# A change to a kernel

A Trainium2 kernel in Tile. Each change is traced through the code before it is run; then its result is given, and at the end why.

## The inputs

From the reference program:

~~~python
D_MODEL = 1024
BATCH = 1
SEQ = 256
DEPTH = 2
HEAD_DIM = 64
ROT_DIM = HEAD_DIM // 4
ROPE_THETA = 500000.0
NORM_EPS = 1e-6
NEG_INF = -1e30
MOBA_HEADS = 8
MOBA_BLOCK = 256
MOBA_TOPK = 3
MOBA_Q_CHUNK = 32
NSA_HEADS = 8
NSA_KV_HEADS = 2
NSA_GROUP = NSA_HEADS // NSA_KV_HEADS
NSA_CMP_LEN = 32
NSA_CMP_STRIDE = 16
NSA_CMP_HIDDEN = 256
NSA_SEL_BLOCK = 64
NSA_SEL_TOPK = 16
NSA_WINDOW = 512
NSA_Q_CHUNK = 32
NSA_FORCE = 1e4
DIFF_HEADS = 8
DIFF_QK_DIM = HEAD_DIM
DIFF_V_DIM = 2 * HEAD_DIM
DIFF_Q_CHUNK = 128
FFN_HIDDEN = -(-8 * D_MODEL // (3 * 256)) * 256
MOBA_W = MOBA_HEADS * HEAD_DIM
NSA_Q_W = NSA_HEADS * HEAD_DIM
NSA_KV_W = 3 * 2 * NSA_KV_HEADS * HEAD_DIM
NSA_GATE_W = 3 * NSA_HEADS
SPARSE_IN = 3 * MOBA_W + NSA_Q_W + NSA_KV_W + NSA_GATE_W
SPARSE_SPLITS = [MOBA_W, 2 * MOBA_W, 3 * MOBA_W, 3 * MOBA_W + NSA_Q_W, 3 * MOBA_W + NSA_Q_W + NSA_KV_W]
SPARSE_OUT = MOBA_W + NSA_Q_W
DIFF_OUT = DIFF_HEADS * DIFF_V_DIM
~~~

The reference program's inputs, by name, type and shape:

~~~text
x: float32 [1, 256, 1024]
c: float32 [1, 1024]
positions: int32 [1, 256]
ada_w: float32 [2, 1024, 6144]
ada_b: float32 [2, 6144]
attn_norm: float32 [2, 1024]
ffn_norm: float32 [2, 1024]
ffn_w_gate: float32 [2, 1024, 2816]
ffn_w_up: float32 [2, 1024, 2816]
ffn_w_down: float32 [2, 2816, 1024]
sp_w_in: float32 [1, 1024, 2840]
sp_w_out: float32 [1, 1024, 1024]
moba_q_norm: float32 [1, 64]
moba_k_norm: float32 [1, 64]
nsa_q_norm: float32 [1, 64]
nsa_k_norm: float32 [1, 3, 64]
nsa_cmp_pos: float32 [1, 2, 32, 64]
nsa_cmp_w1: float32 [1, 2, 32, 64, 256]
nsa_cmp_w2: float32 [1, 2, 256, 64]
diff_w_in: float32 [1, 1024, 3072]
diff_w_out: float32 [1, 1024, 1024]
diff_q_norm: float32 [1, 64]
diff_k_norm: float32 [1, 64]
diff_lambda: float32 [1, 4, 64]
diff_out_norm: float32 [1, 128]
~~~

## The kernel

This version passes the check below. Parts that the changes do not touch are left out, as marked.

~~~python
import math
from contextlib import ExitStack
import numpy as np
import concourse.bass as bass
import concourse.tile as tile
from concourse import bass_isa, mybir
from concourse._compat import with_exitstack
F32 = mybir.dt.float32
F32R = mybir.dt.float32r
I32 = mybir.dt.int32
AF = mybir.ActivationFunctionType
ALU = mybir.AluOpType
AX = mybir.AxisListType
P = 128
S = 256
D = 1024
FF = 2816
NT = S // P
KD = D // P
NEG = -1e30
EPS = 1e-6
RC = 0.703952253
RD = 1.68191391
RSEED = 520226633.0
TWO_PI = 2.0 * math.pi
C1 = 6.28125
C2 = float(np.float32(TWO_PI - C1))
C3 = float(np.float32(TWO_PI - C1 - C2))
RND = 12582912.0
WARM = 0
NQ = 2
def weave(*gens):
    live = [[g, n, 0] for g, n in gens]
    while live:
        live.sort(key=lambda e: (e[2] + 0.5) / e[1])
        e = live[0]
        try:
            next(e[0])
            e[2] += 1
        except StopIteration:
            live.remove(e)
def drain(g):
    for _ in g:
        pass
@with_exitstack
def tile_trunk(ctx: ExitStack, tc: tile.TileContext, x, c, positions, ada_w, ada_b, attn_norm, ffn_norm,
               ffn_w_gate, ffn_w_up, ffn_w_down, sp_w_in, sp_w_out, moba_q_norm, moba_k_norm, nsa_q_norm,
               nsa_k_norm, nsa_cmp_pos, nsa_cmp_w1, nsa_cmp_w2, diff_w_in, diff_w_out, diff_q_norm,
               diff_k_norm, diff_lambda, diff_out_norm, out):
    nc = tc.nc
    V, A, T, G = nc.vector, nc.scalar, nc.tensor, nc.gpsimd
    cp = ctx.enter_context(tc.tile_pool(name="cp", bufs=1))
    wp = ctx.enter_context(tc.tile_pool(name="wp", bufs=1))
    sp = ctx.enter_context(tc.tile_pool(name="sp", bufs=1))
    pp = ctx.enter_context(tc.tile_pool(name="pp", bufs=1, space=bass.MemoryType.PSUM))
    bank_tiles = [pp.tile([P, 512], F32, name=f"bank{i}") for i in range(8)]
    bank_at = {}
    def bank(*group):
        i = bank_at.get(group, 0)
        bank_at[group] = i + 1
        return bank_tiles[group[i % len(group)]]
    ACC, SC, TR, OT, CB = [], [], [], [], []
    PT = []
    def banks(acc, sc, tr, ot, cb=(), pt=()):
        ACC[:], SC[:], TR[:], OT[:], CB[:], PT[:] = acc, sc, tr, ot, cb, pt
    banks([0, 1, 2], [4, 5], [6, 7], [3], [3])
    FACC = (0, 1, 2, 3)
    FGU = (4, 5, 6, 7)
    uid = [0]
    def nm(s):
        uid[0] += 1
        return f"{s}{uid[0]}"
    def tmp(shape, tag, bufs, dt=F32):
        return sp.tile(shape, dt, name=nm(tag), tag=tag, bufs=bufs)
    dma = nc.sync.dma_start
    def gdma(*a):
        return tc.keep_in_program_order(nc.gpsimd.dma_start(*a))
    closed = {}
    chain = []
    def mm(o, lhsT, rhs, start, stop):
        ins = T.matmul(o, lhsT=lhsT, rhs=rhs, start=start, stop=stop).ins
        key = o.tensor.name
        if start and key in closed:
            tc.add_manual_dep(ins, closed[key], mybir.DependencyInfo(mybir.DependencyClass.NoSync,
                                                                    mybir.DependencyReason.DATA))
        if stop:
            closed[key] = ins.name
        if chain:
            if chain[0]:
                tc.add_manual_dep(ins, chain[0], mybir.DependencyInfo(mybir.DependencyClass.NoSync,
                                                                     mybir.DependencyReason.DATA))
            chain[0] = ins.name
        return ins
    cs_raw = cp.tile([P, 8], F32, name="cs_raw")
    xs = cp.tile([P, NT, D], F32, name="xs")
    ident = cp.tile([P, P], F32, name="ident")
    ones = cp.tile([P, P], F32, name="ones")
    G.memset(ones, 1.0)
    tc.keep_in_program_order(G.affine_select(out=ident, in_=ones, pattern=[[1, P]], compare_op=ALU.is_equal, fill=0.0,
                                             base=0, channel_multiplier=-1))
    bias = cp.tile([P, D], F32, name="bias")
    cth = cp.tile([P, 8], F32, name="cth")
    cs = cp.tile([P, 8], F32, name="cs")
    dma(cs_raw, c[0].rearrange("(p t) -> p t", t=8))
    A.activation(out=cth, in_=cs_raw, func=AF.Tanh, scale=0.5)
    V.scalar_tensor_tensor(out=cs, in0=cth, scalar=1.0, in1=cs_raw, op0=ALU.add, op1=ALU.mult)
    V.tensor_scalar(out=cs, in0=cs, scalar1=0.5, scalar2=None, op0=ALU.mult)
    def rsqrt(src, n, eps, sign=1.0, eng=None):
        w = tmp([P, 16], "rs_w", 4)[:, 0:n]
        y = tmp([P, 16], "rs_y", 6)[:, 0:n]
        a = tmp([P, 16], "rs_a", 4)[:, 0:n]
        b = tmp([P, 16], "rs_b", 4)[:, 0:n]
        E = eng or (V if n == 1 else G)
        def scalar(o, i, m, c_):
            E.tensor_scalar(out=o, in0=i, scalar1=m, scalar2=c_, op0=ALU.mult, op1=ALU.add)
        def mul(o, i0, i1):
            E.tensor_tensor(out=o, in0=i0, in1=i1, op=ALU.mult)
        def add_mul(o, i, c_, j):
            if E is V:
                V.scalar_tensor_tensor(out=o, in0=i, scalar=c_, in1=j, op0=ALU.add, op1=ALU.mult)
            else:
                G.tensor_scalar(out=i, in0=i, scalar1=c_, scalar2=None, op0=ALU.add)
                mul(o, i, j)
        def yyw():
            if n == 1:
                V.scalar_tensor_tensor(out=a, in0=y, scalar=w, in1=y, op0=ALU.mult, op1=ALU.mult)
            else:
                mul(a, y, y)
                mul(a, a, w)
        scalar(w, src, -RC, -RC * eps)
        scalar(y.bitcast(I32), w.bitcast(I32), -0.5, RSEED)
        yyw()
        add_mul(y, a, RD, y)
        yyw()
        scalar(b, a, sign * 0.375 / (RC * RC), sign * 1.25 / RC)
        mul(b, b, a)
        add_mul(y, b, sign * 1.875, y)
        return y
    def split(src, hi, lo):
        i1 = A.activation(out=hi, in_=src, func=AF.Copy)
        i2 = V.tensor_tensor(out=lo, in0=src, in1=hi.bitcast(F32), op=ALU.subtract)
        return i1, i2
    hold = []
    anc = []
    def after(i, j):
        tc.add_manual_dep(i.ins, j.ins.name, mybir.DependencyInfo(mybir.DependencyClass.NoSync,
                                                                 mybir.DependencyReason.DATA))
    def raw_tile():
        return wp.tile([P, 1024], F32, name=nm("raw"), tag="raw", bufs=5)
    FIRST = [("nkv", 2), ("nkv", 2), ("tok4", 2), ("tok4", 2), ("qTm", 1), ("kTm", 1), ("vm", 1), ("kTn", 1),
             ("mod", 2), ("mod", 2), ("qT", 1), ("ada_acc", 2), ("araw", 2), ("araw", 2), None]
    def first_raw():
        if not FIRST:
            return raw_tile()
        at = FIRST.pop(0)
        if at is None:
            return bias
        if at[0] == "araw":
            return wp.tile([P, 1024], F32, name=nm("araw"), tag="araw", bufs=2)
        return tmp([P, 1024], *at)
    ring = dict(more=[], n=0)
    def more_units(*pairs):
        ring.update(more=pairs, n=0)
    def unit_tiles():
        i = ring["n"] % (5 + len(ring["more"]))
        ring["n"] += 1
        if i < 5:
            return [wp.tile([P, 1024], F32R, name=nm(g), tag=g, bufs=5) for g in ("hi", "lo")]
        if ring["more"][i - 5][0] == "araw":
            return [wp.tile([P, 1024], F32R, name=nm(g), tag=g, bufs=2) for g in ("araw", "araw")]
        return [tmp([P, 1024], g, 2 if g in ("nkv", "tok4", "ada_acc", "mod") else 1, F32R) for g in ring["more"][i - 5]]
    def wunit(src, k, n):
        raw = raw_tile()
        hi, lo = unit_tiles()
        m = k * n
        dma(raw[:, 0:m].rearrange("p (k n) -> p k n", k=k), src)
        i1, i2 = split(raw[:, 0:m], hi[:, 0:m], lo[:, 0:m])
        if hold:
            h = hold.pop(0)
            if h:
                after(i1, h[1])
                after(i2, h[0])
        return (hi[:, 0:m].rearrange("p (k n) -> p k n", k=k), lo[:, 0:m].rearrange("p (k n) -> p k n", k=k))
    def mm3(o, sh, sl, mh, ml, first, last):
        mm(o, lhsT=sh, rhs=mh, start=first, stop=False)
        mm(o, lhsT=sh, rhs=ml, start=False, stop=False)
        mm(o, lhsT=sl, rhs=mh, start=False, stop=last)
    rows = {}
    cols = {}
    gcol = cp.tile([P, 4, 8], F32, name="gcol")
    bcol = cp.tile([P, 12, 8], F32, name="bcol")
    pend = []
    def settle():
        while pend:
            pend.pop(0)()
    def ada(i, j, pin=False, lag=3):
        acc = tmp([P, D], "ada_acc", 2)
        gate = j in (2, 5)
        if gate:
            A.activation(out=acc, in_=bias, func=AF.Copy, scale=ident[:, i * 6 + j:i * 6 + j + 1])
        src = ada_w[i].rearrange("(p t) n -> p t n", t=8)
        for k in range(8):
            raw = wp.tile([P, 1024], F32, name=nm("araw"), tag="araw", bufs=2)
            ld = dma(raw, src[:, k, j * D:(j + 1) * D])
            if pin:
                tc.keep_in_program_order(ld)
            if k == 0 and not gate:
                A.activation(out=acc, in_=raw, func=AF.Copy, scale=cs[:, 0:1])
            else:
                ins = V.scalar_tensor_tensor(out=acc, in0=raw, scalar=cs[:, k:k + 1], in1=acc, op0=ALU.mult,
                                             op1=ALU.add)
                tc.keep_in_program_order(ins)
            if k == lag:
                settle()
            yield
        def rows_done():
            m = rows[(i, j)] = tmp([P, D], "mod", 2)
            for f in range(2):
                b = bank(*(TR or FGU))
                fs = slice(f * 512, (f + 1) * 512)
                mm(b, lhsT=ones, rhs=acc[:, fs], start=True, stop=True)
                A.activation(out=m[:, fs], in_=b, func=AF.Copy)
        def cols_done():
            b = bank(*(TR or FGU))
            V.memset(b[:, 0:256], 0.0)
            for g in range(4):
                mm(b[32 * g:32 * g + 1, 0:256], lhsT=ones[:, 0:1], rhs=acc[:, g * 256:(g + 1) * 256], start=True,
                   stop=True)
            col_done(i, j, slice(0, 8), row_groups_T(b, b[:, 256:512]))
        pend.append(rows_done if gate else cols_done)
    def row_group_mm(b, k, srcs):
        for g, r in enumerate(srcs):
            mm(b[32 * g:32 * g + 1, 0:256], lhsT=cs[:, k:k + 1], rhs=r, start=(k == 0), stop=(k == 7))
    def row_groups_T(b, bt):
        row = tmp([P, 512], "w2k", 4)[:, 0:256]
        A.activation(out=row, in_=b[:, 0:256], func=AF.Copy)
        for e in range(2):
            T.transpose(out=bt[:, e * P:(e + 1) * P], in_=row[:, e * P:(e + 1) * P], identity=ident)
        return bt[:, 0:256].rearrange("p (e g r) -> p g e r", e=2, g=4)[:, :, :, 0]
    def ada_pe(i, j, b):
        src = ada_w[i].rearrange("(p t) n -> p t n", t=8)
        V.memset(b[:, 0:256], 0.0)
        for k in range(8):
            raw = raw_tile()
            dma(raw, src[:, k, j * D:(j + 1) * D])
            row_group_mm(b, k, [raw[:, g * 256:(g + 1) * 256] for g in range(4)])
            yield
        if j in (2, 5):
            m = rows[(i, j)] = tmp([P, D], "mod", 2)
            row = tmp([P, 512], "w2k", 4)[:, 0:256]
            A.activation(out=row, in_=b[:, 0:256], func=AF.Copy)
            for f in range(2):
                b = bank(*TR)
                for g in range(2):
                    r = slice(32 * (2 * f + g), 32 * (2 * f + g) + 1)
                    mm(b[:, g * 256:(g + 1) * 256], lhsT=ones[r, :], rhs=row[r, :], start=True, stop=True)
                A.activation(out=m[:, f * 512:(f + 1) * 512], in_=b, func=AF.Copy)
        else:
            col_done(i, j, slice(0, 8), row_groups_T(b, bank(*TR)))
        yield
    def col_done(i, j, ks, b):
        if (i, j) not in cols:
            cols[(i, j)] = cp.tile([P, 8], F32, name=nm("col"))
        o = cols[(i, j)][:, ks]
        gc = gcol[:, j // 4 * 2 + i, ks]
        bc = bcol[:, i * 6 + j, ks]
        if len(b.shape) == 3:
            o, gc, bc = (a.rearrange("p (g e) -> p g e", e=2) for a in (o, gc, bc))
        V.tensor_tensor(out=o, in0=b, in1=bc, op=ALU.add)
        if j in (1, 4):
            V.scalar_tensor_tensor(out=o, in0=o, scalar=1.0, in1=gc, op0=ALU.add, op1=ALU.mult)
    early = tmp([P, 512], "w2k", 4)[:, 0:P]
    def ada_first(q, acc_bank, col_bank):
        src = ada_w[0].rearrange("(p t) n -> p t n", t=8)[:, :, 0:2 * D].rearrange("p t (j n) -> p t j n", j=2)
        W = D // NQ
        m = W // P
        V.memset(acc_bank[:, 0:2 * P], 0.0)
        for k in range(8):
            raw = first_raw().rearrange("p (j n) -> p j n", j=2)
            dma(raw, src[:, k, :, q * W:(q + 1) * W])
            for g in range(m):
                mm(acc_bank[32 * g:32 * g + 1, 0:2 * P].rearrange("p (j n) -> p j n", j=2), lhsT=cs[:, k:k + 1],
                   rhs=raw[:, :, g * P:(g + 1) * P], start=(k == 0), stop=(k == 7))
            if q == 0 and k in (1, 3):
                dma(xs[:, k // 2, :], x[0, k // 2 * P:(k // 2 + 1) * P, :])
            if q == 0 and k == 2:
                dma(early[0:96, :], ada_b.rearrange("i (t p) -> (i t) p", p=P))
                for n, w in enumerate((attn_norm, ffn_norm)):
                    dma(early[96 + n * 16:112 + n * 16, :], w.rearrange("i (t p) -> (i t) p", p=P))
        if q == 0:
            T.transpose(out=col_bank[:, 0:P], in_=early, identity=ident)
            A.activation(out=bcol.rearrange("p n t -> p (n t)"), in_=col_bank[:, 0:96], func=AF.Copy)
# ... lines 293 to 301 left out
    def sumsq_x(t, f, ss, junk):
        fs = slice(f * 512, (f + 1) * 512)
        A.activation(out=junk[:, fs], in_=xs[:, t, fs], func=AF.Square, accum_out=ss[:, f:f + 1])
    def norm_stats(t, ss, xn):
        s1 = tmp([P, 1], "ss1", 2)
        V.tensor_tensor(out=s1, in0=ss[:, 0:1], in1=ss[:, 1:2], op=ALU.add)
        r = rsqrt(s1, 1, D * EPS)
        i1 = A.activation(out=xn[:, 0:512], in_=xs[:, t, 0:512], func=AF.Copy, scale=r)
        i2 = V.tensor_scalar(out=xn[:, 512:1024], in0=xs[:, t, 512:1024], scalar1=r, scalar2=None, op0=ALU.mult)
        return i2, i1
    def norm_T(t, f, xn, b):
        for k in range(4):
            T.transpose(out=(b[k % 2] if type(b) is tuple else b)[:, k * P:(k + 1) * P], in_=xn[:, f * 512 + k * P:f * 512 + (k + 1) * P], identity=ident)
    def norm_out(i, js, t, f, b, ht):
        sh, sc = cols[(i, js)], cols[(i, js + 1)]
        hf = tmp([P, 4, P], "w2k", 4)
        for k in range(4):
            kk = f * 4 + k
            if k % 2:
                V.tensor_scalar(out=hf[:, k, :], in0=(b[1] if type(b) is tuple else b)[:, k * P:(k + 1) * P], scalar1=sc[:, kk:kk + 1],
                                scalar2=sh[:, kk:kk + 1], op0=ALU.mult, op1=ALU.add)
                ks = slice(k - 1, k + 1)
                h = split(hf[:, ks], ht[0][:, ks, t * P:(t + 1) * P], ht[1][:, ks, t * P:(t + 1) * P])
            else:
                A.activation(out=hf[:, k, :], in_=(b[0] if type(b) is tuple else b)[:, k * P:(k + 1) * P], func=AF.Identity, scale=sc[:, kk:kk + 1],
                             bias=sh[:, kk:kk + 1])
        return h[1], h[0]
    def big():
        return sp.tile([P, 4, S], F32R, name=nm("bigT"), tag="bigT", bufs=6)
    def new_hts():
        return [(big(), big()) for _ in range(2)]
    HOLD = {(0, 3): (4, 0, 4, 0, 0), (1, 0): (0, 0, 0, 0, 0), (1, 3): (4, 0, 4, 0, 0)}
    def res_norm(t, bs, g, i, js, hts):
        last = hts is None
        ss = tmp([P, 2], "ss2", 2)
        xn = tmp([P, D], "xn", 2)
        for f in range(2):
# ... lines 339 to 342 left out
            if last:
                dma(out[0, t * P:(t + 1) * P, fs], xs[:, t, fs])
            else:
                sumsq_x(t, f, ss, xn)
        if not last:
            h = norm_stats(t, ss, xn)
            n0, n1, n2, n3, n4 = HOLD[(i, js)]
            if t == 0:
                hold[:] = [None] * n0 + [h] * n1
            else:
                hold.extend([h] * n3)
            for f in range(2):
                b = bank(6, 7)
                norm_T(t, f, xn, b)
                h = norm_out(i, js, t, f, b, hts[f])
            hold.extend([h] * (n4 if t else n2))
    def proj_units(w, c0, n, us):
        return [wunit(w[u * 256:(u + 1) * 256, c0:c0 + n].rearrange("(k p) n -> p k n", p=P), 2, n) for u in us]
    def proj_mm(hts, o, t, u, wu):
        hi, lo = wu
        ts = slice(t * P, (t + 1) * P)
        for kk in range(2):
            k = u * 2 + kk
            hh, hl = hts[k // 4]
            mm3(o, hh[:, k % 4, ts], hl[:, k % 4, ts], hi[:, kk, :], lo[:, kk, :], k == 0, k == KD - 1)
    def proj(hts, w, c0, n, done, t_outer=False):
        bs = [bank(*ACC) for _ in range(NT)]
        if t_outer:
            us = proj_units(w, c0, n, range(4))
            for t in range(NT):
                for u in range(4):
                    proj_mm(hts, bs[t][:, 0:n], t, u, us[u])
                yield
        else:
            for u in range(4):
                wu, = proj_units(w, c0, n, [u])
# ... lines 379 to 382 left out
    BS = [[bank_tiles[t * 2 + f] for f in range(2)] for t in range(NT)]
    def row_mm(t, k, ah, al, wu, first, last, fs=(0, 1)):
        hi, lo = wu
        for f in fs:
            c = slice(f * 512, (f + 1) * 512)
            mm3(BS[t][f], ah, al, hi[:, 0, c], lo[:, 0, c], first, last)
    def row_unit(w, k):
        return wunit(w[k * P:(k + 1) * P, :].rearrange("(k p) n -> p k n", p=P), 1, D)
    def out_proj(ots, w, order, g, nxt, pre=()):
        n = len(order)
        def one(t, m, wu, fs=(0, 1)):
            k = order[m]
            oh, ol = ots[k // 4]
            ts = slice(t * P, (t + 1) * P)
            row_mm(t, k, oh[:, k % 4, ts], ol[:, k % 4, ts], wu, m == 0, m == n - 1, fs)
        H = (3, 3)[nxt[0]]
        for m in range(H):
            wu = pre[m] if m < len(pre) else row_unit(w, order[m])
            for t in range(NT):
                one(t, m, wu)
            yield
        us = [pre[m] if m < len(pre) else row_unit(w, order[m]) for m in range(H, n)]
        for t in range(NT):
            chain[:] = chain or [None]
            for fs in ((0,), (1,)):
                for m in range(H, n):
                    one(t, m, us[m - H], fs)
            if t:
                chain[:] = []
            res_norm(t, BS, g, *nxt)
            yield
    def ffn(i, hts, nxt, before_tail):
        acts = {}
        NJ = FF // 256
        def gu_units(j, w):
            return [wunit(w[u * 512:(u + 1) * 512, j * 256:(j + 1) * 256].rearrange("(k p) n -> p k n", p=P), 4, 256)
                    for u in range(2)]
        def swish(dst, bg, bu):
            A.activation(out=dst, in_=bg, func=AF.Silu)
            V.tensor_tensor(out=dst, in0=dst, in1=bu, op=ALU.mult)
        def act_tile(j):
            act = tmp([P, 1024], ("qTm", "kTm", "vm")[j % 3], 1, F32R)
            acts[j] = (act[:, 0:512], act[:, 512:1024])
            return acts[j]
        def gate_up_first(js):
# ... lines 428 to 430 left out
            for t in range(NT):
                ts = slice(t * P, (t + 1) * P)
                for j in js:
                    ah, al = (a.rearrange("p (f n) -> p f n", f=2) for a in acts[j])
                    b = bank(4, 5)
                    for e in range(2):
                        for k in range(KD):
                            hi, lo = us[j][e][k // 4]
                            hh, hl = hts[k // 4]
                            mm3(b[:, e * 256:(e + 1) * 256], hh[:, k % 4, ts], hl[:, k % 4, ts], hi[:, k % 4, :],
                                lo[:, k % 4, :], k == 0, k == KD - 1)
                    th = tmp([P, 512], "w2k", 4)[:, 0:256]
                    swish(th, b[:, 0:256], b[:, 256:512])
# ... lines 444 to 448 left out
        def gate_up(j):
            res = []
            for w in (ffn_w_gate[i], ffn_w_up[i]):
                us = gu_units(j, w)
                b = bank(*FGU)
                for f in range(2):
                    for k in range(KD):
                        hi, lo = us[k // 4]
                        hh, hl = hts[k // 4]
                        cc = slice(f * P, (f + 1) * P)
                        mm3(b[:, f * S:(f + 1) * S], hi[:, k % 4, cc], lo[:, k % 4, cc], hh[:, k % 4, :],
                            hl[:, k % 4, :], k == 0, k == KD - 1)
                res.append(b)
# ... lines 462 to 465 left out
        def down_mm(t, k, wu, fs=(0, 1)):
            ah, al = acts[k // 2]
            cc = slice((k % 2) * S + t * P, (k % 2) * S + (t + 1) * P)
            row_mm(t, k, ah[:, cc], al[:, cc], wu, k == 0, k == FF // P - 1, fs)
        def down(j):
            for k in (2 * j, 2 * j + 1):
                wu = row_unit(ffn_w_down[i], k)
                for t in range(NT):
                    down_mm(t, k, wu)
                yield
        F, L = 2, 3
# ... lines 477 to 497 left out
    def sumsq(src, heads, dst):
        sq = tmp([P, 512], "w2k", 4)[:, 0:heads * 64].rearrange("p (h d) -> p h d", d=64)
        A.activation(out=sq, in_=src, func=AF.Square)
        V.tensor_reduce(out=dst, in_=sq, axis=AX.X, op=ALU.add)
    def rot(dst, src, t, tab, heads):
        u = tmp([P, 8, 16], "rot", 2)[:, 0:heads]
        V.tensor_tensor(out=u[:, :, 0:8], in0=src[:, :, 8:16],
                        in1=rn[:, t, tab:tab + 1, 0:8].broadcast_to([P, heads, 8]), op=ALU.mult)
        V.tensor_tensor(out=u[:, :, 8:16], in0=src[:, :, 0:8],
                        in1=rn[:, t, tab:tab + 1, 8:16].broadcast_to([P, heads, 8]), op=ALU.mult)
        V.tensor_tensor(out=dst[:, :, 0:16], in0=src[:, :, 0:16],
                        in1=rc[:, t, tab:tab + 1, :].broadcast_to([P, heads, 16]), op=ALU.mult)
        V.tensor_tensor(out=dst[:, :, 0:16], in0=dst[:, :, 0:16], in1=u, op=ALU.add)
    def tok4():
        a = tmp([P, 1024], "tok4", 2)
        return [a[:, t * 512:(t + 1) * 512] for t in range(NT)]
    def transpose4(src, dst, scale):
        b = bank(*(PT or TR))
        for k in range(4):
            T.transpose(out=b[:, k * P:(k + 1) * P], in_=src[:, k * P:(k + 1) * P], identity=ident)
        A.activation(out=dst, in_=b.rearrange("p (k n) -> p k n", k=4), func=AF.Copy, scale=scale)
    def evac(bs, heads=8):
        ss = tmp([P, NT, 8], "ss", 2)
        rs = [a.rearrange("p (h d) -> p h d", d=64) for a in tok4()]
        for t in range(NT):
            b3 = bs[t].rearrange("p (h d) -> p h d", d=64)
            kr = rs[t]
            A.activation(out=kr, in_=b3, func=AF.Copy)
            sumsq(b3, heads, ss[:, t, :])
        return rs, ss.rearrange("p t h -> p (t h)")
    def prep_q(qT, nrs, tab, scale):
        def done(bs):
            qs, ss = evac(bs)
            yield
            r = rsqrt(ss, 16, 64 * EPS, -1.0, None)
            for t in range(NT):
                rot(qs[t], qs[t], t, tab, 8)
                transpose4(qs[t].rearrange("p h d -> p (h d)"), qT[:, :, t * P:(t + 1) * P], scale)
            G.tensor_copy(out=nrs.rearrange("p t h -> p (t h)"), in_=r)
            yield
        return done
    def prep_k(kT, tab, scale):
        def done(bs):
            ks, ss = evac(bs)
            yield
            r = rsqrt(ss, 16, 64 * EPS, 1.0, None)
            for t in range(NT):
                V.tensor_tensor(out=ks[t], in0=ks[t],
                                in1=r[:, t * 8:(t + 1) * 8].unsqueeze(2).broadcast_to([P, 8, 64]), op=ALU.mult)
                rot(ks[t], ks[t], t, tab, 8)
                transpose4(ks[t].rearrange("p h d -> p (h d)"), kT[:, :, t * P:(t + 1) * P], scale)
                yield
        return done
    def prep_v(v):
        def done(bs):
            for t in range(NT):
                A.activation(out=v[t], in_=bs[t], func=AF.Copy)
            yield
        return done
    def setup_rope():
        brow = tmp([P, 512], "w2k", 4)
        posi = cp.tile([NT, P], I32, name="posi")
# ... lines 560 to 567 left out
        gq = cp.tile([P, 8, 16], F32, name="gq")
# ... lines 569 to 571 left out
        pos_r = cp.tile([NT, P], F32, name="pos_r")
# ... lines 573 to 577 left out
        ang = cp.tile([P, 2, NT, 8], F32, name="ang")
        red = cp.tile([P, 2, NT, 8], F32, name="red")
        trig = cp.tile([P, 2, NT, 8], F32, name="trig")
# ... lines 581 to 594 left out
        nsin = cp.tile([P, NT, 8], F32, name="nsin")
# ... lines 596 to 602 left out
    def setup_small(h):
        ga = cp.tile([6, 2, 64], F32, name="ga")
        gb = cp.tile([6, 2, 64], F32, name="gb")
        g8 = cp.tile([6, 1], F32, name="g8")
# ... lines 607 to 622 left out
        lsum = cp.tile([P, 2], F32, name="lsum")
        lscr = cp.tile([P, 64], F32, name="lscr")
# ... lines 625 to 634 left out
        zeros = cp.tile([P, 16], F32, name="zeros")
# ... lines 636 to 645 left out
    LAM_INIT = 0.8 - 0.6 * float(np.exp(-0.3))
    fcol = cp.tile([P, 6], F32, name="fcol")
    rc = cp.tile([P, NT, 8, 16], F32, name="rc")
    rn = cp.tile([P, NT, 8, 16], F32, name="rn")
    nlam = cp.tile([P, 1], F32, name="nlam")
    lamp = tmp([P, 512], "od", 2)[:, 0:256].rearrange("p (a d) -> p a d", a=4)
    gout = cp.tile([P, P], F32, name="gout")
    posn = cp.tile([64, 64], F32, name="posn")
    w2s = cp.tile([P, 2, 2, 64], F32, name="w2s")
    w2d = cp.tile([P, 2, 2, 64], F32, name="w2d")
    maskc = cp.tile([P, S], F32, name="maskc")
    maskm = cp.tile([P, NT, 16], F32, name="maskm")
    valid0 = cp.tile([P, 16], F32, name="valid0")
    blk = cp.tile([P, 8], F32, name="blk")
    def fc(n):
        return fcol[:, n:n + 1]
    def softmax_maps(qks, nrs):
        bs = [bank(*SC) for _ in qks]
        for n in range(2):
            for b, (qh, kh) in zip(bs, qks):
                if n == 0:
                    mm(b[:, 0:P], lhsT=qh[:, 0:P], rhs=kh[:, 0:P], start=True, stop=True)
                else:
                    mm(b[:, P:P + S], lhsT=qh[:, P:S], rhs=kh, start=True, stop=True)
        res = [(tmp([P, 384], "s", 4), tmp([P, 2], "sm", 6)) for _ in qks]
# ... lines 671 to 678 left out
    SEG = ((0, P), (P, S))
    def normalise(s, sm):
        for t, (o, n) in enumerate(SEG):
            if t == 0:
                A.activation(out=s[:, o:o + n], in_=s[:, o:o + n], func=AF.Copy, scale=sm[:, t:t + 1])
            else:
                V.tensor_scalar(out=s[:, o:o + n], in0=s[:, o:o + n], scalar1=sm[:, t:t + 1], scalar2=None,
                                op0=ALU.mult)
    def transpose_map(s):
        b = bank(*TR)
        for k in range(3):
            T.transpose(out=b[:, k * P:(k + 1) * P], in_=s[:, k * P:(k + 1) * P], identity=ident)
        pT = tmp([P, 384], "pT", 4)
        A.activation(out=pT[:, 0:384], in_=b[:, 0:384], func=AF.Copy)
        return pT
    def av(os, vs, pTs, first, last):
        for o, v, pT in zip(os, vs, pTs):
            mm(o, lhsT=v(0), rhs=pT[:, 0:S], start=first, stop=False)
        for o, v, pT in zip(os, vs, pTs):
            mm(o[:, P:S], lhsT=v(1), rhs=pT[:, S:S + P], start=False, stop=last)
    def nsa_first(hts):
        w = sp_w_in[0]
        spec = [(1536, 512, (0, 1)), (2048, 512, (2, 3)), (2560, 280, (4, 5))]
        xn = [tmp([P, D], "xn", 2) for _ in range(NT)]
        def out_half(f):
            for t in range(NT):
                b = bank_tiles[6 + t if f or not t else 5]
                norm_T(t, f, xn[t], b)
                lst[:] = [norm_out(0, 0, t, f, b, hts[f])]
        lst = []
        def half(n, f, wus=None):
            c0, w_, bi = spec[n]
            for e in range(2):
                u = 2 * f + e
                wu = wus[e] if wus else proj_units(w, c0, w_, [u])[0]
                for t in range(NT):
                    proj_mm(hts, bank_tiles[bi[t]][:, 0:w_], t, u, wu)
        def stats():
            for t in range(NT):
                ss = tmp([P, 2], "ss2", 2)
                for e in range(2):
                    sumsq_x(t, e, ss, xn[t])
                norm_stats(t, ss, xn[t])
# ... lines 722 to 737 left out
    def nsa_phase(hts):
        qT = tmp([P, 1024], "qT", 1).rearrange("p (k n) -> p k n", k=4)
        nrs = tmp([P, NT, 8], "nrs", 2)
        kvt = [tmp([P, 1024], "nkv", 2)[:, 0:768] for _ in range(NT)]
        kv = [a.rearrange("p (v r n) -> p v r n", v=2, r=3) for a in kvt]
        kr, vv = ([a.rearrange("p (v r g d) -> p v r g d", v=2, r=3, g=2)[:, e] for a in kvt] for e in range(2))
        gts = tmp([P, NT, 24], "gts", 1)
        def kv_done(part):
            def done(bs):
                nb = 2 if part == 0 else 1
                r0 = 0 if part == 0 else 2
                ss = tmp([P, NT, nb, 2], "ss", 2)
                for t in range(NT):
# ... lines 751 to 769 left out
        it = nsa_first(hts)
        qd = prep_q(qT, nrs, 2, fc(0))(next(it))
        next(qd)
        k0 = kv_done(0)(next(it))
# ... lines 774 to 779 left out
        yield
        kT = tmp([P, 1024], "kTn", 1).rearrange("p (r g n) -> p r g n", r=2, g=2)
        kd = []
        k4 = tok4()
        for t in range(NT):
            kd.append(k4[t].rearrange("p (a r d) -> p a r d", r=2, d=64))
# ... lines 786 to 806 left out
        for v in range(2):
            b = bank(*TR)
            for t in range(NT):
                T.transpose(out=b[:, t * P:(t + 1) * P],
                            in_=(kr if v == 0 else vv)[t][:, 0].rearrange("p g d -> p (g d)"), identity=ident)
            kp = tmp([P, 512], "w2k", 4)[:, 0:256].rearrange("p (g n) -> p g n", g=2)
            for g in range(2):
                for par in range(2):
                    A.activation(out=kp[par * 64:(par + 1) * 64, g, :],
                                 in_=b[g * 64:(g + 1) * 64, 0:S].rearrange("p (j two) -> p j two", two=2)[:, :, par],
                                 func=AF.Copy, scale=fcol[g * 64:(g + 1) * 64, 1:2] if v == 0 else 1.0)
            xb = tmp([P, 512], "od", 2)[:, 0:480].rearrange("p (t g n) -> p t g n", t=16, g=2)
            for g in range(2):
# ... lines 820 to 826 left out
            for u in range(4):
                raw = raw_tile().rearrange("p (k n) -> p k n", k=4)
                dma(raw, w1[u * 512:(u + 1) * 512, :].rearrange("(k p) n -> p k n", p=P))
                for kk in range(4):
                    k = u * 4 + kk
                    mm(b[0:30, 0:256], lhsT=xb[:, k].rearrange("p g n -> p (g n)"), rhs=raw[:, kk, :],
                       start=(k == 0), stop=(k == 15))
                yield
# ... lines 835 to 845 left out
            if v == 0:
# ... lines 847 to 849 left out
                for half in range(2):
                    hs = slice(half * 64, (half + 1) * 64)
                    A.activation(out=kcT[hs, :, half, 0:15], in_=bo[hs, 0:30].rearrange("p (g n) -> p g n", g=2),
                                 func=AF.Copy)
            else:
                vc = tmp([P, 512], "w2k", 4)[0:16, 0:P].rearrange("p (g d) -> p g d", g=2)
                for g in range(2):
# ... lines 857 to 873 left out
        for t in range(NT):
            for pr in range(4):
                o = (t * 4 + pr) * 32
                mm(b[:, o:o + 32], lhsT=qT[:, pr, t * P:(t + 1) * P],
                   rhs=kcT[:, pr // 2].rearrange("p h n -> p (h n)"), start=True, stop=True)
        for t in range(NT):
# ... lines 880 to 901 left out
        yield
        box.update(qT=qT, nrs=nrs, kT=kT, vv=vv, gts=gts, vblk=vblk, pcT=pcT)
    box = {}
    def nsa_heads(oh, ol):
        qT, nrs, kT, vv, gts, vblk, pcT = (box[k] for k in ("qT", "nrs", "kT", "vv", "gts", "vblk", "pcT"))
        for pr in range(4):
            g = pr // 2
            ob = bank(*OT)
            os = [ob[e * 64:(e + 1) * 64, 0:S] for e in range(2)]
            for br in range(2):
                res = softmax_maps([(qT[e * 64:(e + 1) * 64, pr, :], kT[e * 64:(e + 1) * 64, br, g, :])
                                    for e in range(2)],
                                   [lambda t, h=pr * 2 + e: nrs[:, t, h:h + 1] for e in range(2)])
                pTs = []
                for e, (s, sm) in enumerate(res):
                    V.reciprocal(out=sm, in_=sm)
                    V.tensor_tensor(out=sm, in0=sm, in1=gts[:, :, (1 + br) * 8 + pr * 2 + e], op=ALU.mult)
                    normalise(s, sm)
                    pTs.append(transpose_map(s))
                yield
                av(os, [lambda kc: vv[kc][:, 1 + br, g, :]] * 2, pTs, br == 0, False)
            for e, o in enumerate(os):
                mm(o, lhsT=vblk[:, pr * 2 + e, :], rhs=pcT, start=False, stop=True)
            anc.append(split(ob[:, 0:S], oh[:, pr, :], ol[:, pr, :])[::-1])
            yield
    def moba_proj(hts):
        w = sp_w_in[0]
        qT = tmp([P, 1024], "qTm", 1).rearrange("p (k n) -> p k n", k=4)
        kT = tmp([P, 1024], "kTm", 1).rearrange("p (k n) -> p k n", k=4)
        vt = tmp([P, NT, 512], "vm", 1)
        v = [vt[:, t, :] for t in range(NT)]
        nrs = tmp([P, NT, 8], "nrs", 2)
        box2.update(qT=qT, kT=kT, v=v, nrs=nrs)
        yield from proj(hts, w, 512, 512, prep_k(kT, 1, fc(4)))
        yield from proj(hts, w, 0, 512, prep_q(qT, nrs, 0, 1.0))
        yield from proj(hts, w, 1024, 512, prep_v(v))
    box2 = {}
    def moba_heads(oh, ol):
        qT, kT, v, nrs = (box2[k] for k in ("qT", "kT", "v", "nrs"))
        for pr in range(4):
            res = softmax_maps([(qT[e * 64:(e + 1) * 64, pr, :], kT[e * 64:(e + 1) * 64, pr, :]) for e in range(2)],
                               [lambda t, h=pr * 2 + e: nrs[:, t, h:h + 1] for e in range(2)])
            pTs = []
            for s, sm in res:
                V.reciprocal(out=sm, in_=sm)
                normalise(s, sm)
                pTs.append(transpose_map(s))
            yield
            ob = bank(*OT)
            av([ob[e * 64:(e + 1) * 64, 0:S] for e in range(2)],
               [lambda kc, h=pr * 2 + e: v[kc][:, h * 64:(h + 1) * 64] for e in range(2)], pTs, True, True)
            anc.append(split(ob[:, 0:S], oh[:, pr, :], ol[:, pr, :])[::-1])
            yield
    def diff_proj(hts, part, st):
        w = diff_w_in[0]
        qT = tmp([P, 1024], "qT" if part == 0 else "qTm", 1).rearrange("p (k n) -> p k n", k=4)
        kT = tmp([P, 1024], "kTn" if part == 0 else "kTm", 1).rearrange("p (k n) -> p k n", k=4)
        if part == 0:
            vt = tmp([P, NT, 512], "vm", 1)
            v = [vt[:, t, :] for t in range(NT)]
        else:
            v = [tmp([P, 1024], "nkv", 2)[:, 0:512] for _ in range(NT)]
        nrs = tmp([P, NT, 8], "nrs", 2)
        st[part] = (qT, kT, v, nrs)
        yield from proj(hts, w, 1024 + part * 512, 512, prep_k(kT, 7, fc(5)), part == 0)
        yield from proj(hts, w, part * 512, 512, prep_q(qT, nrs, 6, 1.0))
        yield from proj(hts, w, 2048 + part * 512, 512, prep_v(v))
    def diff_heads(part, st, oh, ol):
        qT, kT, v, nrs = st[part]
        def finish(pr, od, ss):
            r = rsqrt(ss, 4, P * EPS, 1.0, V)
            for h2 in range(2):
                hh = pr * 2 + h2
                b = bank(3)
                for t in range(NT):
                    V.scalar_tensor_tensor(out=od[:, h2, t, :], in0=od[:, h2, t, :],
                                           scalar=r[:, h2 * 2 + t:h2 * 2 + t + 1], in1=gout, op0=ALU.mult, op1=ALU.mult)
                    T.transpose(out=b[:, t * P:(t + 1) * P], in_=od[:, h2, t, :], identity=ident)
                anc.append(split(b[:, 0:S], oh[:, hh, :], ol[:, hh, :])[::-1])
                yield
        prev = None
        for pr in range(2):
            od = tmp([P, 512], "od", 2).rearrange("p (h t d) -> p h t d", h=2, t=NT)
            ss = tmp([P, 4], "dss", 3)
            for h2 in range(2):
                hh = pr * 2 + h2
                ps = softmax_maps([(qT[e * 64:(e + 1) * 64, hh, :], kT[e * 64:(e + 1) * 64, hh, :]) for e in range(2)],
                                  [lambda t, h=hh * 2 + e: nrs[:, t, h:h + 1] for e in range(2)])
                yield
                (s0, m0), (s1, m1) = ps
                V.reciprocal(out=m1, in_=m1)
                V.scalar_tensor_tensor(out=m1, in0=m1, scalar=nlam, in1=m0, op0=ALU.mult, op1=ALU.mult)
                V.reciprocal(out=m0, in_=m0)
                for t, (o, n) in enumerate(SEG):
                    V.scalar_tensor_tensor(out=s0[:, o:o + n], in0=s1[:, o:o + n], scalar=m1[:, t:t + 1],
                                           in1=s0[:, o:o + n], op0=ALU.mult, op1=ALU.add)
                aT = transpose_map(s0)
                ob = bank(*OT)
                vh = lambda kc: v[kc][:, hh * P:(hh + 1) * P]
                mm(ob[:, 0:P], lhsT=aT[:, 0:P], rhs=vh(0), start=True, stop=True)
                mm(ob[:, P:S], lhsT=aT[:, P:S], rhs=vh(0), start=True, stop=False)
                mm(ob[:, P:S], lhsT=aT[:, S:S + P], rhs=vh(1), start=False, stop=True)
                sq = tmp([P, 512], "w2k", 4)
                for t in range(NT):
                    A.activation(out=od[:, h2, t], in_=ob[:, t * P:(t + 1) * P], func=AF.Copy, scale=m0[:, t:t + 1])
                    A.activation(out=sq[:, t * P:(t + 1) * P], in_=od[:, h2, t], func=AF.Square,
                                 accum_out=ss[:, h2 * 2 + t:h2 * 2 + t + 1])
                yield
                if prev is not None:
                    yield from prev
                    prev = None
            fin = finish(pr, od, ss)
            if pr == 0:
                prev = fin
            else:
                yield from fin
    def first(g, n):
        for _ in range(n):
            if next(g, g) is g:
                return
            yield
    def late(*gens):
        for g in gens:
            yield from g
    hts = new_hts()
    np_ = nsa_phase(hts)
    next(np_)
    on = (big(), big())
    om = (big(), big())
    nh = nsa_heads(*on)
    weave((late(np_, first(nh, 6)), 22), (moba_proj(hts), 20), (ada(0, 2, pin=True), 9))
    hts = new_hts()
    banks([], [0, 1, 2], [4, 5], [6, 7])
    settle()
    more_units()
    ordr = [4, 5, 6, 7, 0, 1, 2, 3]
    pre = [row_unit(sp_w_out[0], ordr[m]) for m in range(1)]
    weave((late(nh, moba_heads(*om)), 22), (late(*[ada_pe(0, j, bank_tiles[3]) for j in (4, 3)]), 14))
    more_units(('qT', 'kTn'), ('tok4', 'tok4'))
    banks([], [], FGU, [])
    ring.update(n=len(pre))
    drain(out_proj([om, on], sp_w_out[0], ordr, rows[(0, 2)], (0, 3, hts), pre))
    nxt = new_hts()
    mods = [ada(0, 5), ada(1, 1), ada(1, 0), ada(1, 2), ada(1, 4), ada(1, 3)]
    more_units(("qT", "kTn"), ("nkv", "nkv"), ("tok4", "tok4"))
    weave((ffn(0, hts, (1, 0, nxt), settle), 45), (late(*mods), 54))
    settle()
    hts = nxt
    st = {}
    banks([0, 1, 2], [4, 5], [6, 7], [3])
    more_units()
    drain(diff_proj(hts, 0, st))
    more_units()
    oa = (big(), big())
    weave((diff_heads(0, st, *oa), 12), (diff_proj(hts, 1, st), 18))
    ob_ = (big(), big())
    hts = new_hts()
    more_units(('qT', 'kTn'), ('tok4', 'tok4'))
    banks([], [0, 1, 2], [4, 5], [6, 7])
    drain(diff_heads(1, st, *ob_))
    banks([], [], FGU, [])
    drain(out_proj([oa, ob_], diff_w_out[0], range(8), rows[(1, 2)], (1, 3, hts)))
    more_units(("qT", "kTn"), ("nkv", "nkv"), ("tok4", "tok4"))
    weave((ffn(1, hts, (0, 0, None), settle), 45), (ada(1, 5), 30))
_INS = ['x', 'c', 'positions', 'ada_w', 'ada_b', 'attn_norm', 'ffn_norm', 'ffn_w_gate', 'ffn_w_up', 'ffn_w_down',
        'sp_w_in', 'sp_w_out', 'moba_q_norm', 'moba_k_norm', 'nsa_q_norm', 'nsa_k_norm', 'nsa_cmp_pos', 'nsa_cmp_w1',
        'nsa_cmp_w2', 'diff_w_in', 'diff_w_out', 'diff_q_norm', 'diff_k_norm', 'diff_lambda', 'diff_out_norm']
_OUTS = [((1, S, D), 'float32')]
def kernel(**inputs):
    import numpy as _np
    import concourse.bacc as _bacc
    import concourse.tile as _tile
    from concourse import mybir as _mybir
    from concourse.bass_utils import run_bass_kernel_spmd as _run
    nc = _bacc.Bacc("TRN2", target_bir_lowering=False, num_devices=1)
    arrays, args = {}, []
    for name in _INS:
        a = _np.ascontiguousarray(inputs[name])
        arrays[f"in_{name}_dram"] = a
        args.append(nc.dram_tensor(f"in_{name}_dram", a.shape, _mybir.dt.from_np(a.dtype), kind="ExternalInput").ap())
    for i, (shape, dtype) in enumerate(_OUTS):
        dt = _mybir.dt.from_np(_np.dtype(dtype))
        args.append(nc.dram_tensor(f"out_{i}_dram", shape, dt, kind="ExternalOutput").ap())
    with _tile.TileContext(nc, schedule_with_timeline_sim=True) as tc:
        tile_trunk(tc, *args)
    r = _run(nc, [arrays], core_ids=[0])
    got = tuple(r.results[0][f"out_{i}_dram"] for i in range(len(_OUTS)))
    return got[0]
~~~

## The check

Each version is built for the chip and then run in the instruction-level simulator with its race detector on. The run must end, and the outputs must be finite and agree with the reference within bounds. A version can fail by a data race, a semaphore race, a deadlock, NaN or inf, wrong values, a read of memory that it has not written, or a refusal by the build. The simulator fills memory that was never written with NaN and refuses most reads of bytes that still belong to an earlier tile. Tile gives a tile its slot at its first write; tiles of one tag take their slots in the order in which the code first writes them, while other ready work may be reordered; a deadlock over slots is found when the kernel is built. The race detector takes semaphore waits and drains, with what follows from them, as order. Queue order serves between TensorE's matmuls and transposes, except in the row-tile case below; on another engine it does not order a compute instruction's write after an earlier compute instruction's read, whatever the distance. It also counts as data races, when nothing orders them, two engines on one PSUM bank and 32-partition quadrant, reads included; two matmuls from different row tiles of one tiling mode into one bank and quadrant; and two Pool instructions in which different Q7 cores both read or both write the same 16 partitions, the cores being counted from each operand's start partition. A wait on an engine's compute instruction covers its earlier compute instructions. Most reads of SBUF or PSUM bytes last written under another tensor's name are refused, padding included.

## Change 1, to the kernel above

~~~diff
--- before.py
+++ after.py
@@ -27,7 +27,7 @@
 C2 = float(np.float32(TWO_PI - C1))
 C3 = float(np.float32(TWO_PI - C1 - C2))
 RND = 12582912.0
-WARM = 0
+INPLACE = False
 NQ = 2
 def weave(*gens):
     live = [[g, n, 0] for g, n in gens]
@@ -146,7 +146,7 @@
         tc.add_manual_dep(i.ins, j.ins.name, mybir.DependencyInfo(mybir.DependencyClass.NoSync,
                                                                  mybir.DependencyReason.DATA))
     def raw_tile():
-        return wp.tile([P, 1024], F32, name=nm("raw"), tag="raw", bufs=5)
+        return wp.tile([P, 1024], F32, name=nm("raw"), tag="raw", bufs=3)
     FIRST = [("nkv", 2), ("nkv", 2), ("tok4", 2), ("tok4", 2), ("qTm", 1), ("kTm", 1), ("vm", 1), ("kTn", 1),
              ("mod", 2), ("mod", 2), ("qT", 1), ("ada_acc", 2), ("araw", 2), ("araw", 2), None]
     def first_raw():
@@ -158,22 +158,29 @@
         if at[0] == "araw":
             return wp.tile([P, 1024], F32, name=nm("araw"), tag="araw", bufs=2)
         return tmp([P, 1024], *at)
-    ring = dict(more=[], n=0)
-    def more_units(*pairs):
-        ring.update(more=pairs, n=0)
+    R6 = ("ring",) * 6
+    units = dict(first=[], cyc=list(R6), n=0)
+    def plan(first, cyc):
+        units.update(first=list(first), cyc=list(cyc), n=0)
     def unit_tiles():
-        i = ring["n"] % (5 + len(ring["more"]))
-        ring["n"] += 1
-        if i < 5:
-            return [wp.tile([P, 1024], F32R, name=nm(g), tag=g, bufs=5) for g in ("hi", "lo")]
-        if ring["more"][i - 5][0] == "araw":
-            return [wp.tile([P, 1024], F32R, name=nm(g), tag=g, bufs=2) for g in ("araw", "araw")]
-        return [tmp([P, 1024], g, 2 if g in ("nkv", "tok4", "ada_acc", "mod") else 1, F32R) for g in ring["more"][i - 5]]
+        if units["first"]:
+            at = units["first"].pop(0)
+        else:
+            at = units["cyc"][units["n"] % len(units["cyc"])]
+            units["n"] += 1
+        if at == "ring":
+            n = units["r"] = (units.get("r", -1) + 1) % 6
+            return [(wp, f"{g}{n}", 1) for g in ("hi", "lo")]
+        n = dict(araw=2, nkv=2, tok4=2, ada_acc=2)
+        return [(wp if g == "araw" else sp, g, n.get(g, 1)) for g in (at if type(at) is tuple else (at, at))]
     def wunit(src, k, n):
-        raw = raw_tile()
-        hi, lo = unit_tiles()
+        ht, lt = unit_tiles()
         m = k * n
+        hi = ht[0].tile([P, 1024], F32R, name=nm(ht[1]), tag=ht[1], bufs=ht[2])
+        once = INPLACE and lt[2] == 1
+        raw = lt[0].tile([P, 1024], F32, name=nm(lt[1]), tag=lt[1], bufs=1) if once else raw_tile()
         dma(raw[:, 0:m].rearrange("p (k n) -> p k n", k=k), src)
+        lo = lt[0].tile([P, 1024], F32R, name=nm(lt[1]), tag=lt[1], bufs=lt[2])
         i1, i2 = split(raw[:, 0:m], hi[:, 0:m], lo[:, 0:m])
         if hold:
             h = hold.pop(0)
@@ -1024,6 +1031,7 @@
         for g in gens:
             yield from g
     hts = new_hts()
+    FFN_PLAN = (("nkv", "araw") + R6 + (("qT", "kTn"), "tok4"), ("nkv",) + R6 + (("qT", "kTn"), "tok4"))
     np_ = nsa_phase(hts)
     next(np_)
     on = (big(), big())
@@ -1033,35 +1041,33 @@
     hts = new_hts()
     banks([], [0, 1, 2], [4, 5], [6, 7])
     settle()
-    more_units()
+    plan((), R6)
     ordr = [4, 5, 6, 7, 0, 1, 2, 3]
     pre = [row_unit(sp_w_out[0], ordr[m]) for m in range(1)]
     weave((late(nh, moba_heads(*om)), 22), (late(*[ada_pe(0, j, bank_tiles[3]) for j in (4, 3)]), 14))
-    more_units(('qT', 'kTn'), ('tok4', 'tok4'))
+    plan(R6[1:] + (('qT', 'kTn'), 'tok4'), R6)
     banks([], [], FGU, [])
-    ring.update(n=len(pre))
     drain(out_proj([om, on], sp_w_out[0], ordr, rows[(0, 2)], (0, 3, hts), pre))
     nxt = new_hts()
     mods = [ada(0, 5), ada(1, 1), ada(1, 0), ada(1, 2), ada(1, 4), ada(1, 3)]
-    more_units(("qT", "kTn"), ("nkv", "nkv"), ("tok4", "tok4"))
+    plan(*FFN_PLAN)
     weave((ffn(0, hts, (1, 0, nxt), settle), 45), (late(*mods), 54))
     settle()
     hts = nxt
     st = {}
     banks([0, 1, 2], [4, 5], [6, 7], [3])
-    more_units()
+    plan((), R6 + ("araw", "ada_acc"))
     drain(diff_proj(hts, 0, st))
-    more_units()
     oa = (big(), big())
     weave((diff_heads(0, st, *oa), 12), (diff_proj(hts, 1, st), 18))
     ob_ = (big(), big())
     hts = new_hts()
-    more_units(('qT', 'kTn'), ('tok4', 'tok4'))
+    plan(R6 + (('qT', 'kTn'), 'tok4'), R6)
     banks([], [0, 1, 2], [4, 5], [6, 7])
     drain(diff_heads(1, st, *ob_))
     banks([], [], FGU, [])
     drain(out_proj([oa, ob_], diff_w_out[0], range(8), rows[(1, 2)], (1, 3, hts)))
-    more_units(("qT", "kTn"), ("nkv", "nkv"), ("tok4", "tok4"))
+    plan(*FFN_PLAN)
     weave((ffn(1, hts, (0, 0, None), settle), 45), (ada(1, 5), 30))
 _INS = ['x', 'c', 'positions', 'ada_w', 'ada_b', 'attn_norm', 'ffn_norm', 'ffn_w_gate', 'ffn_w_up', 'ffn_w_down',
         'sp_w_in', 'sp_w_out', 'moba_q_norm', 'moba_k_norm', 'nsa_q_norm', 'nsa_k_norm', 'nsa_cmp_pos', 'nsa_cmp_w1',
~~~

### Trace

1. Hunks in diff order.
 - `WARM` goes and `INPLACE = False` arrives.
 - `raw_tile` drops from 5 to 3 buffers.
 - `more_units` and the old `ring` dict become `plan`, `units` and a new `unit_tiles` that returns (pool, tag, bufs). Tags `hi`/`lo` with 5 buffers become `hi0..hi5`/`lo0..lo5` with one each.
 - `wunit` makes hi, then raw, then lo.
 - `FFN_PLAN` is added.
 - The later hunks replace each `more_units` call. Tags `araw` and `ada_acc` become possible homes of weight units.

2. Space. Each [P,1024] F32 or F32R tile is 4096 bytes per partition. Before, the affected `wp` tags took raw 20480, hi 20480 and lo 20480, in all 61440. After, they take raw 12288 and twelve ring tags 49152, in all 61440. `araw` keeps 2 slots, and `nkv`, `tok4`, `ada_acc`, `qT` and `kTn` keep their counts (2, 2, 2, 1, 1) and widths. Growth is zero bytes.

3. Does Python itself go through? `at` is either `"ring"`, a tag string or a pair. `("qT","kTn")` is a tuple and is iterated; `"tok4"` becomes `(at, at)`. All plan arguments are tuples: `R6[1:] + (('qT','kTn'), 'tok4')` has seven entries. `units.get("r", -1)` starts at slot 0, and `plan` updates only `first`, `cyc` and `n`, so the rotation survives it. A use of `WARM` or of `more_units` in left-out lines cannot be seen, and no printed line has one.

4. Names. `nm` appends the counter to the tag: `hi0` with 112 gives `hi0112`. Could two names meet? All six prefixes have equal length and the counter never repeats, so equal strings would need equal counters. Each `wunit` still calls `nm` three times, so every later name such as `ss1..` or `ss2..` is the same as before.

5. First write and first read. `INPLACE and lt[2] == 1` is False, so raw comes from `raw_tile()`. The DMA writes `raw[:, 0:m]`, `split` writes `hi[:, 0:m]` and then `lo[:, 0:m]`, and the returned views cover only `0:m`. For the 280-column projection m is 560 and nothing reads past it. The lo subtraction reads SBUF only, as before, and all tiles are 128 partitions from 0. No new operand form appears, and Tile sees every access through tiles.

6. Raw at 3 slots. Are more than three raws alive at once in code order? `wunit` loads and splits one before returning; `ada_pe` uses one before `yield`; the w1 loop uses one per u; `ada_first` takes 15 tiles from `FIRST` and only the sixteenth from `raw_tile`. A raw waiting for its hi slot waits for an older unit's matmuls, which lie earlier in code. Three slots cost overlap, and no cycle follows from the printed lines.

7. Ring in the sparse projections. Initial `cyc` is six ring places. `proj` with `t_outer` holds 4 units; other uses hold one. Unit n waits for unit n-6. The holding pattern of `nsa_first` is partly left out; it worked with five places, and a place now comes round one unit later.

8. Sparse `out_proj`. `plan((), R6)`, then `pre` takes ring slot r. No unit is made in the heads weave. The next plan gives five ring places r+1..r+5, then (qT,kTn), then tok4: with `pre`, eight units for eight rows, all distinct. The first three are consumed before the five held ones. qT and kTn were last read by `nsa_heads`, finished in the weave before. That is safe. The diff `out_proj` has R6 plus two, again eight distinct places.

9. Diff projections: cycle R6, araw, ada_acc. Twelve units per part, so araw carries units 6, 14 and 22, and ada_acc 7, 15 and 23. Do any `ada` tiles still live there? `settle()` before `hts = nxt` issues the last reads of `acc`, and all mods are exhausted. Each pair takes both slots of its tag, hi then lo, adjacent in code; the maximum held is four units. The readers come before reuse eight units later. Rows (1,2) sit in `mod`, which no unit uses.

10. FFN start. The first list is nkv, araw, six ring, (qT,kTn), tok4. `gate_up_first` with F = 2 indexes `us[j][e][k // 4]`: 2 x 2 x 2 = 8 units together, being nkv, araw and six ring slots. All are distinct whatever the phase of r. Unit 8 gets (qT,kTn), unit 9 tok4, unit 10 nkv again. The steady cycle is nine units against eight before; the tail with L = 3 holds six.

11. The delicate one: `ada(0, 5)` runs beside it with `tag="araw", bufs=2`. The weave starts `ada` first (0.5/54 < 0.5/45), so its k=0 raw is written and read. Then unit 1 takes both araw slots until its last matmul, at t = 1 of the first j. If `gate_up_first` yields in between (lines 428 to 430 and 444 to 448 are left out), ada's next raw has to wait for matmuls later in code. Do those matmuls need ada? They need `hts`, built from cols (0,3) and (0,4), which `ada_pe` finished, and banks 4 and 5, freed by `swish`. The ada DMA is not pinned here (`pin` False), so other loads may pass it.

12. The remaining question in that place is the V instruction under `tc.keep_in_program_order(ins)`. Should it also hold back the unmarked V multiply in `swish`, then bank 4's reuse at t = 1, the araw release and that V instruction would form a cycle. It takes both an unseen yield and a strict reading of the call. The swish multiply is not marked and other ready work may be reordered; the printed lines do not establish the cycle. The same place exists in `ffn(1)` with `ada(1, 5)`.

13. `settle` at `k == lag` emits matmuls from older accumulators, into FGU banks through `bank(*(TR or FGU))`, unchanged. The `hold` manual dependencies still attach to i1 and i2 in the same unit order and point back to earlier norm instructions, so no backward edge arises from the new sequence.

14. Weighing. Values do not change: the same splits and matmuls run in other homes. Space is equal to the byte and the place counts match the units held. The riskiest access is the unit in `araw` beside ada's stream; it closes on `hts` being independent of that stream and on the unpinned `ld`. The residual risk is a slot deadlock there. The forecast is that the version passes.

Verdict before the run: it passes the check (chance of passing: 75 in 100).

### Result

The version passed the check.

## Why change 1 passed

A near version deadlocked:

~~~text
DeadlockException: Deadlock detected!
Tile lo042_303 (needed by I-305, InstTensorTensor from kernel.py::141) is waiting for a slot of tag 'lo0' of pool 'wp' (bufs=1); all of that tag's slots are held by lo041_301.
Tile lo145_309 (needed by I-311, InstTensorTensor from kernel.py::141) is waiting for a slot of tag 'lo1' of pool 'wp' (bufs=1); all of that tag's slots are held by lo144_307.
Tile lo248_315 (needed by I-317, InstTensorTensor from kernel.py::141) is waiting for a slot of tag 'lo2' of pool 'wp' (bufs=1); all of that tag's slots are held by lo247_313.
[cut]
~~~

From that version to this one:

~~~diff
--- before.py
+++ after.py
@@ -28,5 +28,5 @@
 C3 = float(np.float32(TWO_PI - C1 - C2))
 RND = 12582912.0
-WARM = 0
+INPLACE = False
 NQ = 2
 def weave(*gens):
@@ -178,5 +178,5 @@
         m = k * n
         hi = ht[0].tile([P, 1024], F32R, name=nm(ht[1]), tag=ht[1], bufs=ht[2])
-        once = lt[2] == 1
+        once = INPLACE and lt[2] == 1
         raw = lt[0].tile([P, 1024], F32, name=nm(lt[1]), tag=lt[1], bufs=1) if once else raw_tile()
         dma(raw[:, 0:m].rearrange("p (k n) -> p k n", k=k), src)
~~~

The place that decides is the choice of tags for `raw` and `lo` inside `wunit`. `raw` is filled by the DMA, and its last reader is the subtraction in `split`, `V.tensor_tensor(out=lo, in0=src, ...)`. That same instruction is the first write of `lo`, so `raw` and `lo` must hold slots together.

In the passing version `once = INPLACE and lt[2] == 1` is False, because `INPLACE = False`. `raw` therefore comes from `raw_tile()`, tag `raw` with 3 slots, while `lo` takes its own tag such as `lo0`.

The near version had `once = lt[2] == 1`. Every ring unit then made `raw` and `lo` as two tiles of one tag with `bufs=1`. The message shows exactly this pair: `lo042_303`, needed by `I-305, InstTensorTensor`, waits for the `lo0` slot held by `lo041_301`. The names carry consecutive counters, 41 for `raw` and 42 for `lo`. `lo1` and `lo2` show the same pattern. The holder can be released only after the instruction that is waiting.

The deciding rule comes from the check's statement that a tile gets its slot at its first write, together with the message. The build stopped in the near version, so it gave no program. The passing run is in the simulator; no chip run is shown.

The trace in hindsight. Step 5 decided it: it evaluates `INPLACE and lt[2] == 1` as False and sends `raw` to `raw_tile()`. It does not say what the False branch avoids, two live tiles in one slot. Step 1 is inexact in two points. Not every `more_units` call is replaced: the `more_units()` before `oa` is deleted, so one plan runs through both diff parts, as step 9 rightly counts. The old `unit_tiles` could already place units in `araw` and `ada_acc`; what is new is that printed plans use them. Recounted: 61440 bytes before and after, 15 entries in `FIRST` against 16 loads, twelve units per diff part, a steady FFN cycle of nine against eight. Steps 7, 10, 11 and 12 rest partly on left-out lines of `nsa_first`, `gate_up_first` and the FFN tail. The result settles the doubt of steps 11 and 12: no slot deadlock arises beside the `ada` stream, in either FFN.

To carry over. When a change lets a staging tile and the result computed from it share a tag, check that the tag has at least two slots: if one instruction reads the first tile and makes the first write of the second, `bufs=1` deadlocks at build.
